# A change to a kernel

A Trainium2 kernel in raw Bass. Each change is traced through the code before it is run; then its result is given, and at the end why.

## The inputs

From the reference program:

~~~python
D_MODEL = 1024
BATCH = 1
SEQ = 1024
DEPTH = 1
DEC_BATCH = 8
DEC_SEQ = 8
PAST_LEN = 256
PAGE_SIZE = 128
HEAD_DIM = 64
N_HEADS = D_MODEL // HEAD_DIM
H_A = (3 * N_HEADS) // 8
G_B = N_HEADS // 4
H_C = N_HEADS - H_A - G_B
W_A = H_A * HEAD_DIM
W_B = G_B * HEAD_DIM
W_C = H_C * HEAD_DIM
MIX_WIDTH = W_A + W_B + W_C
GDN_CONV = 4
GDN_CHUNK = 64
CHUNK = 128
FOX_QBLOCK = 128
D_FF = 2816
FFN_CONV = 3
N_IN = 4 * W_A + 2 * H_A + 2 * W_B + 3 * W_C + H_C
EPS = 1e-6
NEG_INF = -1e30
kernel_name = 'hymba_gdn_gmlp_fox_convffn_step'
~~~

The reference program's inputs, by name, type and shape:

~~~text
x_prompt: float32 [1, 1024, 1024]
x_sample: float32 [8, 8, 1024]
state_gdn_conv: float32 [1, 8, 3, 1152]
state_gdn_S: float32 [1, 8, 6, 64, 64]
cache_fox_k: float32 [1, 20, 128, 6, 64]
cache_fox_v: float32 [1, 20, 128, 6, 64]
cache_fox_logf: float32 [1, 20, 128, 6]
state_ffn_conv: float32 [1, 8, 2, 5632]
page_table: int32 [8, 2]
c_prompt: float32 [1, 1024]
c_sample: float32 [8, 1024]
w_ada: float32 [1, 1024, 6144]
b_ada: float32 [1, 6144]
g_pre_mix: float32 [1, 1024]
g_post_mix: float32 [1, 1024]
g_pre_ffn: float32 [1, 1024]
g_post_ffn: float32 [1, 1024]
w_in: float32 [1, 1024, 3218]
w_out: float32 [1, 1024, 1024]
gdn_conv_w: float32 [1, 4, 1152]
gdn_A_log: float32 [1, 6]
gdn_dt_bias: float32 [1, 6]
gdn_norm_g: float32 [1, 64]
chunk_ln_g: float32 [1, 256]
chunk_ln_b: float32 [1, 256]
chunk_w_s: float32 [1, 4, 128, 128]
chunk_b_s: float32 [1, 4, 128]
fox_f_bias: float32 [1, 6]
w_up: float32 [1, 1024, 5632]
ffn_conv_w: float32 [1, 3, 5632]
w_down: float32 [1, 2816, 1024]
~~~

## The kernel

This version passes the check below. Parts that the changes do not touch are left out, as marked.

~~~python
from contextlib import ExitStack
import concourse.bass as bass
import numpy as np
from concourse import mybir
F32 = mybir.dt.float32
BF16 = mybir.dt.bfloat16
F32R = mybir.dt.float32r
I32 = mybir.dt.int32
ACT = mybir.ActivationFunctionType
ALU = mybir.AluOpType
AX = mybir.AxisListType
P = 128
D = 1024
KD = D // P
SEQ = 1024
NT = SEQ // P
NBATCH = 8
SSEQ = 8
NSAMP = NBATCH * SSEQ
TOK = SEQ + NSAMP
HD = 64
H_A, G_B, H_C = 6, 4, 6
# ... lines 23 to 39 left out
COLS = tuple((c, min(THIRD, TOK - c)) for c in range(0, TOK, THIRD))
REST = SEQ - 2 * THIRD
TM_PARTS = ((W_A, 2 * W_B), (0, W_A), (W_A + 2 * W_B, W_C))
# ... lines 43 to 49 left out
C_CAUS = C_ROW48 + H_C * SSEQ
C_BLK = C_CAUS + SSEQ
C_HALF = C_BLK + NBATCH
C_COMB = C_HALF + 2
C_SEL9 = C_COMB + 5 * H_A
C_END = C_SEL9 + NSEQ
D_SEL = 0
D_LVL = D_SEL + 2 * H_A * P
# ... lines 58 to 64 stand in the diff
    i, j = np.arange(P)[:, None], np.arange(P)[None, :]
    c[:, C_ID:C_ID + P] = i == j
    c[:, C_TRI:C_TRI + P] = j >= i
    c[:, C_TRI8:C_TRI8 + NSAMP] = ((j >= i) & (j // SSEQ == i // SSEQ))[:, :NSAMP]
    for q in range(4):
        for h in range(H_A):
            o = C_PAIR + (h // 2) * P + (h % 2) * HD
            c[32 * q + h, o:o + HD] = 1
# ... lines 73 to 88 left out
R_BETA, R_LNQ, R_LNK, R_LNB, R_GC, R_ND, R_REST = 0, H_A, 2 * H_A, 3 * H_A, 32, 64, 96
COMBINED = (((R_BETA, 1.0),),
            ((R_GC, -1.0), (R_LNK, -0.5)),
            ((R_GC, 1.0), (R_LNB, 1.0), (R_LNK, -0.5)),
            ((R_GC, 1.0), (R_LNQ, -0.5)),
            ((R_REST, 1.0), (R_LNK, -0.5)))
def delta_constants():
    c = np.zeros((P, D_END), np.float32)
# ... lines 97 to 105 stand in the diff
    c[:, D_BD:D_BD + P] = i // 16 == j // 16
    c[:, D_MASK:D_MASK + P] = np.where(j >= i, 0.0, NEG)
    c[:, D_MASK + P:D_MASK + 2 * P] = np.where(j > i, 0.0, NEG)
    i, j = i[:NSAMP], j[:, :NSAMP]
    same = i // SSEQ == j // SSEQ
    c[:NSAMP, D_MASK8:D_MASK8 + NSAMP] = np.where((j >= i) & same, 0.0, NEG)
    c[:NSAMP, D_MASK8 + NSAMP:D_MASK8 + 2 * NSAMP] = np.where((j > i) & same, 0.0, NEG)
    return c
def reset_rows():
    r = np.ones((2 * H_A, TOK), np.float32)
# ... lines 116 to 120 left out
    def __init__(self, eng, sem, base=0):
        self.eng, self.sem, self.base, self.n = eng, sem, base, 0
    def link(self, ins, K=None):
# ... lines 124 to 132 left out
    for sem, n in waits:
        eng.wait_ge(sem, n)
def after(eng, sem, n):
    if not (isinstance(n, int) and n <= 0):
        eng.wait_ge(sem, n)
# ... lines 138 to 143 left out
    def sem(name, ahead=0):
        taken.append(nc.alloc_semaphore(name=name))
        if ahead:
            nc.sync.sem_inc(taken[-1], ahead)
        return taken[-1]
    return sem
def flat(ap):
    return ap.rearrange("p a n -> p (a n)")
# ... lines 152 to 171 left out
def token_projection(nc, ctx, K):
    with ExitStack() as own:
        sem = stage_semaphores(nc, own)
        sb = lambda n, s, d=F32: own.enter_context(nc.sbuf_tensor(n, s, d))
# ... lines 176 to 222 left out
        ln_chain, ln_var, ln_v, ln_r, vln_set, mix_mm, ob_chain, ob_set, gate_set, half_set, ws_set, cv_out = (
            sem("tp_" + n) for n in "ln_chain ln_var ln_v ln_r vln_set mix_mm ob_chain ob_set gate_set half_set ws_set cv_out".split())
# ... lines 225 to 230 left out
        def _(sp):
# ... lines 232 to 239 left out
            def raw_load(r):
                s, i = r // 4, r % 4
                c0, n = TM_PARTS[s]
# ... lines 243 to 245 left out
                sp.dma_start(raw[:, r % 2, :, 0:n], K.w_tm_d[:, 2 * i:2 * i + 2, c0:c0 + n]).then_inc(raw_in[r % 2], 16)
# ... lines 247 to 305 left out
        def _(pool):
# ... lines 307 to 324 left out
            def lo(t):
                pool.wait_ge(hi_set, t + 1)
                pool.tensor_tensor(K.h_lo[:, :, cols(t)], hs[:, :, 0:ROWS[t]], K.h_hi[:, :, cols(t)], ALU.subtract).then_inc(lo_set, 1)
# ... lines 328 to 333 left out
            def split(r):
                s, i = r // 4, r % 4
                n = TM_PARTS[s][1]
                pool.wait_ge(whi_set, r + 1)
                pool.tensor_tensor(weights(s)[:, 1, 2 * i:2 * i + 2], raw[:, r % 2, :, 0:n], weights(s)[:, 0, 2 * i:2 * i + 2],
                                   ALU.subtract).then_inc(wlo_p, 1)
# ... lines 340 to 356 left out
        def _(pe):
# ... lines 358 to 402 left out
            def mix(t):
                n = ROWS[t]
                if t == 0:
                    pe.wait_ge(ws_set, 2)
                pe.wait_ge(vln_set, t + 1)
                after(pe, ob_set, t)
                for g in range(G_B):
                    w = wsT[:, g, :] if n == P else wsT8[:, g, :]
                    last = pe.matmul(psM[0:n, g * HD:(g + 1) * HD], w, uv[0:n, t % 2, W_B + g * HD:W_B + (g + 1) * HD],
                                     start=True, stop=True)
                last.then_inc(mix_mm, 1)
# ... lines 414 to 423 left out
            for k in range(STEPS):
# ... lines 425 to 427 left out
                if 1 <= k <= NTT:
                    mix(k - 1)
# ... lines 430 to 434 left out
        def _(act):
# ... lines 436 to 438 left out
            def norm(t):
# ... lines 440 to 443 left out
                act.activation(xt[0:n, t % 2], xt[0:n, t % 2], ACT.Copy, scale=ss[0:n, t % 2, 2:3]).then_inc(xn_set, 1)
            def collect(g):
                act.wait_ge(mod_mm, 2 * g + 2)
                after(act, comb_mm, g - 1)
                act.activation(part[:, g % 2], psP[:], ACT.Copy).then_inc(part_set, 1)
            def split(r):
                s, i = r // 4, r % 4
                n = TM_PARTS[s][1]
                act.wait_ge(raw_in[r % 2], 16 * (r // 2 + 1))
                if s == 2:
                    act.wait_ge(z_mm, NTT)
                act.activation(weights(s)[:, 0, 2 * i:2 * i + 2], raw[:, r % 2, :, 0:n], ACT.Copy).then_inc(whi_set, 1)
            def hi(t):
                act.wait_ge(h_set, t + 1)
                act.activation(K.h_hi[:, :, cols(t)], hs[:, :, 0:ROWS[t]], ACT.Copy).then_inc(hi_set, 1)
            def result(k):
# ... lines 460 to 468 left out
                else:
                    after(act, v_out[t % 2], 32 * (t // 2))
                    act.activation(vs[0:n, t % 2], z, ACT.Copy).then_inc(z_out, 1)
# ... lines 472 to 491 left out
        def _(dve):
# ... lines 493 to 502 left out
            def split(r):
                s, i = r // 4, r % 4
                n = TM_PARTS[s][1]
                dve.wait_ge(whi_set, r + 1)
                dve.tensor_tensor(weights(s)[:, 1, 2 * i:2 * i + 2], raw[:, r % 2, :, 0:n], weights(s)[:, 0, 2 * i:2 * i + 2],
                                  ALU.subtract).then_inc(wlo_d, 1)
# ... lines 509 to 534 left out
            def layernorm(t):
# ... lines 536 to 540 left out
                ln.link(dve.tensor_scalar(v, v, mv[0:n, 0:1], mv[0:n, 3:4], ALU.subtract, ALU.mult))
                ln.link(dve.tensor_tensor(v, v, lng[0:n], ALU.mult))
                dve.tensor_tensor(v, v, lnb[0:n], ALU.add).then_inc(vln_set, 1)
            def gated(t):
# ... lines 545 to 548 left out
                dve.wait_ge(mix_mm, t + 1)
# ... lines 550 to 578 left out
def feature_projection(nc, ctx, K):
    with ExitStack() as own:
        sem = stage_semaphores(nc, own)
        sb = lambda n, s, d=F32: own.enter_context(nc.sbuf_tensor(n, s, d))
# ... lines 583 to 588 left out
        yb = sb("fp_y", [P, 3, TOK])
        sq = sb("fp_sq", [P, TOK])
        rb = sb("fp_r", [2, TOK])
        ln = sb("fp_ln", [2 * H_A, TOK])
# ... lines 593 to 598 left out
        reset = sb("fp_reset", [P, TOK])
        rowx = sb("fp_rowx", [P, TOK])
        rowe = sb("fp_rowe", [P, TOK])
        logf = sb("fp_logf", [P, TOK])
        ps = [own.enter_context(nc.psum_tensor(f"fp_ps{i}", [P, 3, 512], F32)) for i in range(2)]
# ... lines 604 to 617 left out
        PIECES = ((0, 512), (512, 512), (SEQ, NSAMP))
# ... lines 619 to 621 left out
        def _(sp):
# ... lines 623 to 628 left out
            sp.dma_start(K.vx[0:NSAMP, NT], K.scr_v[SEQ:TOK]).then_inc(v_in, 16)
# ... lines 630 to 659 left out
        def _(pe):
            def norm(a, p):
                c, w = PIECES[p]
# ... lines 663 to 704 left out
            for j in range(PAIRS):
                w = K.cst[32:32 + H_A, C_PAIR + j * P:C_PAIR + (j + 1) * P]
                pe.matmul(psR[:, 16 * j:16 * j + NT], w, K.rows[32:32 + H_A, P - 1:SEQ:P], start=True, stop=True)
                last = pe.matmul(psR[:, 16 * j + 8:16 * j + 16], w, K.rows[32:32 + H_A, SEQ + SSEQ - 1:TOK:SSEQ],
# ... lines 709 to 711 left out
        def _(pool):
# ... lines 713 to 718 left out
            def split(i):
                pool.wait_ge(w_hi_set, i + 1)
                after(pool, fm_mm, i - 1)
                pool.tensor_tensor(w_lo[:, i % 2], wf[:, i % 2], w_hi[:, i % 2], ALU.subtract).then_inc(w_lo_set, 1)
# ... lines 723 to 735 left out
        def _(act):
            act.wait_ge(zero_set, 3)
            def split(i):
                act.wait_ge(w_in[i % 2], 16 * (i // 2 + 1))
                after(act, fm_mm, i - 1)
                act.activation(w_hi[:, i % 2], wf[:, i % 2], ACT.Copy).then_inc(w_hi_set, 1)
            def thirds(dst, bank):
                return ((dst[:, 0:2 * THIRD].rearrange("p (a n) -> p a n", a=2), bank[:, 0:2, 0:THIRD]),
                        (dst[:, 2 * THIRD:SEQ], bank[:, 2, 0:REST]))
            def evict(i):
# ... lines 746 to 749 left out
                for o, z in thirds(zp[:, k, TAPS_A - 1:], ps[1 - k]):
                    act.activation(o, z, ACT.Copy)
                act.activation(zs[:, k, :, TAPS_A - 1:], ps[1 - k][:, 2, REST:REST + NSAMP].rearrange("p (b s) -> p b s", s=SSEQ),
                               ACT.Copy).then_inc(fm_out, 1)
# ... lines 754 to 769 left out
            act.activation(K.rows[0:32, SEQ:TOK], sample[0:32], ACT.Sigmoid)
            for o, z in thirds(x, ps[0]):
                act.activation(o, z, ACT.Identity, bias=bias[:, 0:1])
            chain.link(act.activation(x[:, SEQ:TOK], sample, ACT.Identity, bias=bias[:, 0:1]))
# ... lines 774 to 786 left out
            for c in range(FT_C):
# ... lines 788 to 793 left out
                for o, z in thirds(K.qkc[:, c], ps[i % 2]):
                    act.activation(o, z, ACT.Copy, scale=scale)
                act.activation(K.qkc[:, c, SEQ:TOK], ps[i % 2][:, 2, REST:REST + NSAMP], ACT.Copy, scale=scale).then_inc(fm_out, 1)
# ... lines 797 to 803 left out
        def _(dve):
            dve.wait_ge(small_in, 80)
            def conv(i):
# ... lines 807 to 809 left out
                ys = yb[:, i % 3, SEQ:TOK].rearrange("p (b s) -> p b s", s=SSEQ)
# ... lines 811 to 827 left out
            def norm(a):
                after(dve, r_out, 16 * a)
                for p, (c, w) in enumerate(PIECES):
# ... lines 831 to 840 left out
            chain.link(dve.scalar_tensor_tensor(logf[64:96], x[64:96], 0.0, e[64:96], ALU.min, ALU.subtract))
            chain.link(dve.scalar_tensor_tensor(logf[0:32], x[0:32], 0.0, e[0:32], ALU.min, ALU.subtract))
# ... lines 843 to 849 left out
            dve.tensor_tensor(K.rows[96:96 + H_A, 0:SEQ].rearrange("p (t n) -> p t n", n=P),
                              g[:, :, P - 1:P].broadcast_to([H_A, NT, P]), g, ALU.subtract)
            g = K.rows[r, SEQ:TOK].rearrange("p (t n) -> p t n", n=SSEQ)
            chain.link(dve.tensor_tensor(K.rows[96:96 + H_A, SEQ:TOK].rearrange("p (t n) -> p t n", n=SSEQ),
                                         g[:, :, SSEQ - 1:SSEQ].broadcast_to([H_A, NBATCH, SSEQ]), g, ALU.subtract))
# ... lines 855 to 862 left out
def forgetting_attention(nc, ctx, K):
    with ExitStack() as own:
        sem = stage_semaphores(nc, own)
        sb = lambda n, s, d=F32: own.enter_context(nc.sbuf_tensor(n, s, d))
# ... lines 867 to 916 left out
        def spread(eng, n):
# ... lines 918 to 925 left out
            else:
                eng.activation(dst, src, ACT.Copy).then_inc(pt_act, 1)
        def output(eng, q, hh):
# ... lines 929 to 931 left out
            if eng is nc.scalar:
                eng.wait_ge(pv_mm, 2 * q + hh + 1)
                eng.activation(K.h_hi[at], src, ACT.Copy).then_inc(o_act, 1)
            else:
                eng.wait_ge(o_act, 2 * q + hh + 1)
                eng.tensor_tensor(K.h_lo[at], src, K.h_hi[at], ALU.subtract).then_inc(o_dve, 1)
# ... lines 938 to 976 left out
        def _(pe):
# ... lines 978 to 1045 left out
            pe.matmul(psO[1][0:R, 0:NSAMP], K.cst[64:64 + H_C, C_ROW48:C_ROW48 + R], K.rows[64:64 + H_C, SEQ:TOK], start=True, stop=True)\
# ... lines 1047 to 1058 left out
        def _(act):
# ... lines 1060 to 1067 left out
            def spread_c(b):
                act.wait_ge(ca_t, b + 1)
                after(act, ca_v, b)
                for ps, rows in free:
                    act.activation(ptc[rows, 0:NPAGE], ps[rows, 0:NPAGE * R].rearrange("p (c r) -> p c r", c=NPAGE), ACT.Copy)\
                        .then_inc(ca_pt, 1)
                act.activation(ptc[0:SSEQ, NPAGE], psO[1][0:SSEQ, NPAGE * R:(NPAGE + 1) * R], ACT.Copy).then_inc(ca_pt, 1)
# ... lines 1075 to 1091 left out
            for ps, rows in free:
                act.activation(K.h_hi[rows, 5:8, SEQ:TOK], ps[rows, OUT:512].rearrange("p (j t) -> p j t", j=PAIRS), ACT.Copy)\
                    .then_inc(ca_hi, 1)
        @block.vector
        def _(dve):
# ... lines 1097 to 1115 left out
            def decay_c(b):
                dve.wait_ge(page_in[b % 2], LOADS * (b // 2 + 1))
                chain.link(dve.tensor_tensor_scan(dn[:, b % 2, 0:PAST], one, dn[:, b % 2, 0:PAST], 0.0, ALU.mult, ALU.subtract))
# ... lines 1119 to 1156 left out
            for e, (ps, rows) in enumerate(free):
                dve.wait_ge(ca_hi, e + 1)
                dve.tensor_tensor(K.h_lo[rows, 5:8, SEQ:TOK], ps[rows, OUT:512].rearrange("p (j t) -> p j t", j=PAIRS),
                                  K.h_hi[rows, 5:8, SEQ:TOK], ALU.subtract).then_inc(ca_lo, 1)
def delta_rule(nc, ctx, K):
    with ExitStack() as own:
        sem = stage_semaphores(nc, own)
        sb = lambda n, s, d=F32: own.enter_context(nc.sbuf_tensor(n, s, d))
        H, G3, NP, NG = H_A, 3, NT + 1, (NT + 2) // 2
        SEQ_OF = [NT] + list(range(NT))
        SIZE = [NSAMP] + [P] * NT
# ... lines 1168 to 1177 stand in the diff
        bv = sb("dr_bv", [P, NP, H, HD])
        bm = sb("dr_bm", [96, 2, 16, 16])
        bt = sb("dr_bt", [96, NG, 16, 16])
        btT = sb("dr_btT", [96, 2, 16, 16])
        bx = sb("dr_bx", [96, 256])
        td = sb("dr_td", [P, NP, 2, H, 16])
        T = sb("dr_T", [P, 2, H, P])
        TT = sb("dr_TT", [P, 2, H, P])
        X = sb("dr_X", [P, H, P])
        ot = sb("dr_ot", [P, 2, H, P])
        R = sb("dr_R", [P, H, HD])
        oq = sb("dr_oq", [P, H, HD])
        vn = sb("dr_vn", [P, H, HD])
        osb, oo, sq = (stg[:, k, 2 * PAIRS:FT_A, :].rearrange("p w (a d) -> p (w a) d", a=2) for k in range(3))
        tok = sb("dr_tok", [P, 2, W_A + W_B])
        ss = sb("dr_ss", [P, 3, H])
        mhalf = sb("dr_mhalf", [P, H])
        S = sb("dr_S", [P, PAIRS, HD])
        S2 = sb("dr_S2", [P, PAIRS, HD])
        S0 = sb("dr_S0", [P, PAIRS, NBATCH, HD])
        pick = dc[0:NSAMP, D_SEL:D_SEL + 2 * NBATCH * HD].rearrange("p (w b d) -> p w b d", w=2, b=NBATCH)
        kqT = dc[:, D_SEL + 2 * NBATCH * HD:D_SEL + 2 * NBATCH * HD + PAIRS * 2 * NSAMP].rearrange("p (j w t) -> p j w t", j=PAIRS, w=2)
        bank = [own.enter_context(nc.psum_tensor(f"dr_ps{i}", [P, 512], F32)) for i in range(8)]
# ... lines 1201 to 1206 stand in the diff
        (ex_set, ex0_set, x_mm, x_set, y_mm, t_set, tt_set, tt6_set, kq_mm, r_set, r_chain, oq_set, vn_mm, vn_set, s_mm, o_mm,
         s2_set, s_set, osb_set, sq_set, red_set, rn_chain, rn_set, oo_set, og_set, ot_mm, h_set, hh_set) = (
            sem("dr_" + n) for n in ("ex_set ex0_set x_mm x_set y_mm t_set tt_set tt6_set kq_mm r_set r_chain oq_set vn_mm vn_set s_mm "
                                     "o_mm s2_set s_set osb_set sq_set red_set rn_chain rn_set oo_set og_set ot_mm h_set hh_set").split())
        sk_mm, sk_set, pick_set, st_mm, s0_scaled, s0_set, s_out = (
            sem("dr_" + n) for n in "sk_mm sk_set pick_set st_mm s0_scaled s0_set s_out".split())
        g_in, la_out, la_in = ([sem(f"dr_{n}{k}") for k in range(3)] for n in ("g_in", "la_out", "la_in"))
        m_in, tok_in = ([sem(f"dr_{n}{k}") for k in range(2)] for n in ("m_in", "tok_in"))
# ... lines 1215 to 1223 left out
        def substitute(eng, g):
            nb = H * blocks(GROUP[g][0]) * len(GROUP[g])
# ... lines 1226 to 1230 left out
            for r in range(15):
# ... lines 1232 to 1236 left out
                chain.link(eng.tensor_tensor(rest, rest, x, ALU.subtract))
# ... lines 1238 to 1241 left out
        def _(sp):
            sp.dma_start(dc[:], K.dcst_d).then_inc(dc_in, 16)
            def load(i):
                n, c0 = SIZE[i], START[i]
                after(sp, g_mm, 4 * (i - 2))
                sp.dma_start(stg[:, i % 3, :, 0:n], K.scr_qkv[:, :, c0:c0 + n]).then_inc(g_in[i % 3], 16)
# ... lines 1248 to 1252 left out
            def gather(g):
                after(sp, sub_set, g - 1)
                row = 0
                for i in GROUP[g]:
                    sp.wait_ge(la_out[i % 3], 32 * (i // 3 + 1))
                    nb = H * blocks(i)
                    sp.dma_start(bm[row:row + nb, g % 2], K.la_blocks(i, SIZE[i])).then_inc(m_in[g % 2], 16)
                    row += nb
            def solved(g):
                sp.wait_ge(sub_set, g + 1)
                nb = blocks(GROUP[g][0])
                rows, o = H * nb * len(GROUP[g]), 8 * H * GROUP[g][0]
# ... lines 1265 to 1267 left out
            def spread(g):
                sp.wait_ge(t_out[g], 32)
                for i in GROUP[g]:
                    n, nb = SIZE[i], blocks(i)
                    for w in range(2):
                        src = K.scr_T[w, i, 0:H * nb].rearrange("(h b) (r c) -> h b r c", h=H, r=16)
                        sp.dma_start(td[0:n, i, w], src.rearrange("h b r c -> (b r) h c")).then_inc(td_in[g], 16)
            def again(i):
                n, c0 = SIZE[i], START[i]
# ... lines 1277 to 1283 left out
                sp.dma_start(stg[:, i % 3, 0:2 * PAIRS, 0:n], K.scr_qkv[:, 0:2 * PAIRS, c0:c0 + n]).then_inc(g_in[i % 3], 16)
                for a in (1, 0):
                    sp.dma_start(la[0:n, i % 3, :, a, 0:n], K.la_at(i, n, a)).then_inc(la_in[i % 3], 16)
            def gates(i):
                n, c0 = SIZE[i], START[i]
# ... lines 1289 to 1291 left out
                sp.dma_start(tok[0:n, i % 2], K.scr_tok[c0:c0 + n]).then_inc(tok_in[i % 2], 16)
# ... lines 1293 to 1318 left out
            for i in range(4, NP):
                again(i)
                gates(i - 1)
            gates(NP - 1)
            sp.wait_ge(s0_set, PAIRS)
            sp.dma_start(K.s_S, S0[:]).then_inc(s_out, 16)
            sp.wait_ge(s_set, NP)
            sp.dma_start(K.p_S, S[:]).then_inc(s_out, 16)
            sp.wait_ge(s_out, 32)
        @block.gpsimd
        def _(pool):
            pool.memset(mhalf[:], -0.5).then_inc(init, 1)
            pool.memset(S[:], 0.0).then_inc(s_set, 1)
            pool.memset(bt[:], 0.0).then_inc(bt_init, 1)
            pool.wait_ge(bt_init, 1)
            for g in range(NG):
                pool.memset(bt[:, g].rearrange("p r c -> p (r c)")[:, 0:256:17], 1.0).then_inc(bt_init, 1)
            pool.wait_ge(init, 1)
            pool.wait_ge(dc_in, 16)
            def expand(i, w):
                n, nb = SIZE[i], blocks(i)
                dst = (T, TT)[w][0:n, i % 2, :, 0:n].rearrange("p h (b c) -> p h b c", c=16)
                src = td[0:n, i, w].unsqueeze(2).broadcast_to([n, H, nb, 16])
                mask = dc[0:n, D_BD:D_BD + n].rearrange("p (b c) -> p b c", c=16).unsqueeze(1).broadcast_to([n, H, nb, 16])
                pool.wait_ge(td_in[group_of[i]], 32 * len(GROUP[group_of[i]]))
                return pool.tensor_tensor(dst, src, mask, ALU.mult)
            def masked(i, l):
                mask = dc[:, D_LVL + l * P:D_LVL + (l + 1) * P].unsqueeze(1).broadcast_to([P, H, P])
# ... lines 1347 to 1366 left out
            def gate(i):
# ... lines 1368 to 1370 left out
                pool.tensor_tensor(flat(oo[0:n]), flat(oo[0:n]), tok[0:n, i % 2, 0:W_A], ALU.mult).then_inc(og_set, 1)
# ... lines 1372 to 1395 left out
        @block.tensor
        def _(pe):
            def turn_kv(i):
                n = SIZE[i]
                pe.wait_ge(g_in[i % 3], 16 * (i // 3 + 1))
                for w, ps in ((1, bank_k), (2, bank_v)):
                    after(pe, kv_out, 2 * (i - 1) + w)
# ... lines 1403 to 1410 stand in the diff
                    ps = Q[e, x]
                    pe.matmul(ps[0:n, 0:2 * nh * n], id16[0:n, 0:n], mask[:, 0:2 * nh, :], start=True, stop=False)
                    for y in range(nh):
# ... lines 1414 to 1421 stand in the diff
                n = SIZE[i]
                seen = set()
                for x, y in ((0, 0), (0, 1), (1, 0)):
                    for e in range(2):
                        h, r = 4 * x + 2 * y + e, half[e]
                        b = 2 * x + e
                        if b not in seen:
                            pe.wait_ge(e_set, exp_count(i, b))
                            seen.add(b)
                        ins = pe.matmul(Q[e, x][0:n, 2 * y * n:2 * (y + 1) * n], stg[r, i % 3, PAIRS + h // 2, 0:n],
                                        stg[r, i % 3, h // 2:2 * PAIRS:PAIRS, 0:n], start=True, stop=True)
# ... lines 1433 to 1438 stand in the diff
                decays(i)
                if i + 1 < NP:
                    turn_kv(i + 1)
                grams(i)
            def x_of(i, l, g):
                p = i - 1
                if l == 0:
# ... lines 1446 to 1453 left out
                for x in range(G3):
                    h = 2 * x + g
                    if l < 2:
                        last = pe.matmul(A[g][:, x * P:(x + 1) * P], ot[:, l, h, :], T[:, i % 2, h, :], start=True, stop=True)
                    else:
                        last = pe.matmul(A[g][HD:P, x * HD:(x + 1) * HD], la[0:HD, i % 3, h, 1, HD:P], T[0:HD, i % 2, h, 0:HD],
                                         start=True, stop=True)
                last.then_inc(x_mm, 1)
            def y_of(i, l, g):
# ... lines 1463 to 1468 left out
                if l < 2:
                    for x in range(G3):
                        h = 2 * x + g
                        last = pe.matmul(A[g][:, x * P:(x + 1) * P], TT[:, i % 2, h, :], X[:, h, :], start=True, stop=True)
                    last.then_inc(y_mm, 1)
                for x in range(G3):
                    h = 2 * x + g
                    if l < 2:
                        last = pe.matmul(B[g][:, x * P:(x + 1) * P], X[:, h, :], TT[:, i % 2, h, :], start=True, stop=True)
                    else:
                        last = pe.matmul(B[g][0:HD, x * HD:(x + 1) * HD], X[HD:P, h, 0:HD], TT[HD:P, i % 2, h, HD:P],
# ... lines 1480 to 1495 left out
            def new_values(i):
# ... lines 1497 to 1506 left out
                for h in range(H):
                    last = pe.matmul(ps[0:n, h * HD:(h + 1) * HD], TT[0:n, i % 2, h, 0:n], R[0:n, h, :], start=True, stop=True)
                last.then_inc(vn_mm, 1)
            def outputs(i):
# ... lines 1511 to 1513 left out
                if i:
# ... lines 1515 to 1517 left out
                    for h in range(H):
# ... lines 1519 to 1522 left out
                for h in range(H):
                    last = pe.matmul(ps[0:n, h * HD:(h + 1) * HD], la[0:n, i % 3, h, 0, 0:n], vn[0:n, h, :], start=True, stop=True)
                last.then_inc(o_mm, 1)
            def turn_out(i):
# ... lines 1527 to 1530 left out
                for j in range(PAIRS):
                    pe.transpose(C[0][:, j * n:(j + 1) * n], flat(oo[0:n])[:, j * P:(j + 1) * P], K.ident[0:n, 0:n])
# ... lines 1533 to 1553 left out
            def sample_update():
                n = NSAMP
                pe.wait_ge(oq_set, 1)
                for h in range(H):
                    pe.wait_ge(pick_set, h + 1)
                    last = pe.matmul(C[h // 2][half[h % 2], :], ko[0:n, 0, h, :], flat(pick[:, h % 2]), start=True, stop=True)
# ... lines 1560 to 1591 left out
                    y_of(i + 1, 1, 0)
                turn_out(i - 1)
                if more:
                    y_of(i + 1, 1, 1)
                    x_of(i + 1, 2, 0)
                    x_of(i + 1, 2, 1)
                    y_of(i + 1, 2, 0)
                    y_of(i + 1, 2, 1)
# ... lines 1600 to 1605 stand in the diff
            act.activation(mk16[:, 2:4], dc[:, D_MASK:D_MASK + 2 * P].rearrange("p (a t) -> p a t", a=2), ACT.Copy)
# ... lines 1607 to 1612 stand in the diff
                    act.wait_ge(la_out[i % 3], 32 * (i // 3))
                for b, (e, x, nh) in enumerate(BANK):
                    act.wait_ge(e_mm, 4 * i + b + 1)
                    for y in range(nh):
                        h = 4 * x + 2 * y + e
                        act.activation(la[0:n, i % 3, h, :, 0:n],
                                       Q[e, x][0:n, 2 * y * n:2 * (y + 1) * n].rearrange("p (a t) -> p a t", a=2), ACT.Exp,
                                       bias=K.tm[0:n, t, H + h:H + h + 1]).then_inc(e_set, 1)
            def x_out(i, l, g):
                p = i - 1
                act.wait_ge(x_mm, 6 * p + 2 * l + g + 1)
                if l < 2:
                    ins = act.activation(X[:, g::2, :], A[g][:, 0:G3 * P].rearrange("p (h c) -> p h c", h=G3), ACT.Copy)
                else:
                    ins = act.activation(X[HD:P, g::2, 0:HD], A[g][HD:P, 0:G3 * HD].rearrange("p (h c) -> p h c", h=G3), ACT.Copy)
                ins.then_inc(x_set, 1)
            def tt6(i, g):
                p = i - 1
                act.wait_ge(y_mm, 10 * p + 8 + g + 1)
                act.activation(TT[0:HD, i % 2, g::2, HD:P], B[g][0:HD, 0:G3 * HD].rearrange("p (h c) -> p h c", h=G3), ACT.Copy,
                               scale=-1.0).then_inc(tt6_set, 1)
            def values(i):
# ... lines 1635 to 1637 left out
                if i == 1:
                    act.wait_ge(pick_set, H)
                act.activation(flat(vn[0:n]), (C[2] if i else C[3])[0:n, 0:W_A], ACT.Copy).then_inc(vn_set, 1)
# ... lines 1641 to 1645 left out
            def mixed(i):
                n, c0 = SIZE[i], START[i]
                act.wait_ge(ot_mm, i + 1)
                act.activation(K.h_hi[:, 0:3, c0:c0 + n], C[0][:, 0:3 * n].rearrange("p (j c) -> p j c", j=3), ACT.Copy).then_inc(hh_set, 1)
                act.activation(K.h_hi[:, 3:5, c0:c0 + n], C[1][:, 0:2 * n].rearrange("p (j c) -> p j c", j=2), ACT.Copy).then_inc(hh_set, 1)
            act.wait_ge(sk_mm, 1)
            act.activation(kqT[:], C[0][:, 0:PAIRS * 2 * NSAMP].rearrange("p (j w t) -> p j w t", j=PAIRS, w=2), ACT.Copy)\
# ... lines 1653 to 1682 left out
        def _(dve):
            rc = Chain(dve, r_chain)
            def by_head(ap, n):
                return ap.unsqueeze(2).broadcast_to([n, H, HD])
            def prepare(i):
                n, t = SIZE[i], SEQ_OF[i]
                dve.wait_ge(kv_mm, 2 * i + 1)
                dve.tensor_tensor(ko[0:n, i], bank_k[0:n, 0:W_A].rearrange("p (h d) -> p h d", h=H),
                                  by_head(K.ec[0:n, t, 2 * H:3 * H], n), ALU.mult).then_inc(kv_out, 1)
                dve.wait_ge(kv_mm, 2 * i + 2)
                dve.tensor_tensor(bv[0:n, i], bank_v[0:n, 0:W_A].rearrange("p (h d) -> p h d", h=H),
                                  by_head(K.tm[0:n, t, 0:H], n), ALU.mult).then_inc(kv_out, 1)
                for b, (e, x, nh) in enumerate(BANK):
                    dve.wait_ge(g_mm, 4 * i + b + 1)
                    hs = slice(4 * x + e, 4 * x + 2 * nh, 2)
# ... lines 1698 to 1703 stand in the diff
                p = i - 1
                dve.wait_ge(y_mm, 10 * p + 4 * l + 2 * g + 1)
                a, b = (x[g][:, 0:G3 * P].rearrange("p (h c) -> p h c", h=G3) for x in (A, B))
                dve.tensor_tensor(T[:, i % 2, g::2], T[:, i % 2, g::2], a, ALU.subtract).then_inc(t_set, 1)
                dve.wait_ge(y_mm, 10 * p + 4 * l + 2 * g + 2)
                dve.tensor_tensor(TT[:, i % 2, g::2], TT[:, i % 2, g::2], b, ALU.subtract).then_inc(tt_set, 1)
            def residual(i):
                n, t = SIZE[i], SEQ_OF[i]
                ak, aq = K.ec[0:n, t, 0:H], K.ec[0:n, t, H:2 * H]
# ... lines 1713 to 1718 left out
                else:
                    last = dve.tensor_tensor(R[0:n], C[1][0:n, 0:W_A].rearrange("p (h d) -> p h d", h=H), by_head(ak, n), ALU.mult)
                rc.link(last)
                dve.tensor_tensor(R[0:n], bv[0:n, i], R[0:n], ALU.subtract).then_inc(r_set, 1)
# ... lines 1723 to 1726 left out
                else:
                    last = dve.tensor_tensor(oq[0:n], C[2][0:n, 0:W_A].rearrange("p (h d) -> p h d", h=H), by_head(aq, n), ALU.mult)
# ... lines 1729 to 1734 left out
            def out(i):
# ... lines 1736 to 1740 left out
                dve.tensor_tensor(flat(osb[0:n]), flat(oq[0:n]), (C[2] if i else C[3])[0:n, 0:W_A], ALU.add).then_inc(osb_set, 1)
            def mixed(i):
                n, c0 = SIZE[i], START[i]
                for w, (a, b) in enumerate(((0, 3), (3, 5))):
                    dve.wait_ge(hh_set, 2 * i + w + 1)
                    dve.tensor_tensor(K.h_lo[:, a:b, c0:c0 + n], C[w][:, 0:(b - a) * n].rearrange("p (j c) -> p j c", j=b - a),
                                      K.h_hi[:, a:b, c0:c0 + n], ALU.subtract).then_inc(h_set, 1)
# ... lines 1748 to 1751 left out
            def sums(i):
# ... lines 1753 to 1755 left out
                dve.tensor_reduce(ss[0:n, 0], sq[0:n], AX.X, ALU.add).then_inc(red_set, 1)
# ... lines 1757 to 1761 left out
            for h in range(H):
# ... lines 1763 to 1791 left out
def output_projection(nc, ctx, K):
    with ExitStack() as own:
        sem = stage_semaphores(nc, own)
        sb = lambda n, s, d=F32: own.enter_context(nc.sbuf_tensor(n, s, d))
# ... lines 1796 to 1836 left out
        def _(pool):
# ... lines 1838 to 1847 left out
            def lo(t):
                pool.wait_ge(hi_set, t + 1)
                pool.tensor_tensor(K.h_lo[:, :, cols(t)], hf[:, :, 0:ROWS[t]], K.h_hi[:, :, cols(t)], ALU.subtract).then_inc(lo_set, 1)
# ... lines 1851 to 1881 left out
        def _(act):
            def step(t):
# ... lines 1884 to 1891 left out
                act.activation(xn[0:n, k], x1[0:n, k], ACT.Copy, scale=ss[0:n, k, 6:7]).then_inc(xn_set, 1)
            def hi(t):
                act.wait_ge(h2_set, t + 1)
                act.activation(K.h_hi[:, :, cols(t)], hf[:, :, 0:ROWS[t]], ACT.Copy).then_inc(hi_set, 1)
            for kk in range(KD):
                act.wait_ge(raw_in[kk % 2], 16 * (kk // 2 + 1))
                act.activation(wo[:, 0, kk], raw[:, kk % 2], ACT.Copy).then_inc(whi_set, 1)
# ... lines 1899 to 1906 left out
        def _(dve):
            for kk in range(KD):
                dve.wait_ge(whi_set, kk + 1)
                dve.tensor_tensor(wo[:, 1, kk], raw[:, kk % 2], wo[:, 0, kk], ALU.subtract).then_inc(wlo_set, 1)
# ... lines 1911 to 1942 left out
def ffn_up(nc, ctx, K, yT):
    with ExitStack() as own:
        sem = stage_semaphores(nc, own)
        sb = lambda n, s, d=F32: own.enter_context(nc.sbuf_tensor(n, s, d))
# ... lines 1947 to 1953 left out
        cb = sb("fu_cb", [P, TOK])
# ... lines 1955 to 1957 left out
        ps = [own.enter_context(nc.psum_tensor(f"fu_ps{i}", [P, 3, 512], F32)) for i in range(2)]
# ... lines 1959 to 2002 left out
        def _(pool):
            for k in range(2):
                pool.memset(zp[:, k, 0:TAPS_F - 1], 0.0).then_inc(zero_set, 1)
            def split(i, k):
                pool.wait_ge(w_hi_set, i + 1)
                after(pool, mm, i - 1)
                pool.tensor_tensor(w_lo[:, k], wu[:, k], w_hi[:, k], ALU.subtract).then_inc(w_lo_set, 1)
            def tile(i, k):
# ... lines 2011 to 2015 left out
                pool.tensor_copy(flat(pst[:, bass.ds(i, 1)]), zp[:, k, SEQ:SEQ + TAPS_F - 1]).then_inc(copied, 1)
# ... lines 2017 to 2029 left out
        def _(act):
            act.wait_ge(zero_set, 2)
            def split(i, k):
                act.wait_ge(w_in[k], 8 * (i - k) + 16)
                after(act, mm, i - 1)
                act.activation(w_hi[:, k], wu[:, k], ACT.Copy).then_inc(w_hi_set, 1)
            def evict(i, k):
# ... lines 2037 to 2039 left out
                act.activation(zp[:, k, TAPS_F - 1:TAPS_F - 1 + 2 * THIRD].rearrange("p (a n) -> p a n", a=2),
                               ps[k][:, 0:2, 0:THIRD], ACT.Copy)
                act.activation(zp[:, k, TAPS_F - 1 + 2 * THIRD:], ps[k][:, 2, 0:REST], ACT.Copy)
                act.activation(zs[:, k, :, TAPS_F - 1:], ps[k][:, 2, REST:REST + NSAMP].rearrange("p (b s) -> p b s", s=SSEQ),
                               ACT.Copy).then_inc(out, 1)
            def gelu(j):
                act.wait_ge(conv_set, 2 * j + 2)
                act.activation(flat(yT[:, bass.ds(j, 1)]), flat(yT[:, bass.ds(j, 1)]), ACT.Gelu_apprx_tanh).then_inc(gelu_set, 1)
# ... lines 2048 to 2059 left out
        def _(dve):
            dve.wait_ge(small_in, 32)
            def conv(j, k):
# ... lines 2063 to 2065 left out
                yp = flat(y[:, :, 0:SEQ])
                ys = y[:, :, SEQ:TOK].rearrange("p a (b s) -> p (a b) s", s=SSEQ)
                dve.wait_ge(out, i + 1)
                dve.wait_ge(halo, i + 1)
                for tap in range(TAPS_F):
                    w = flat(cw[:, bass.ds(i, 1), tap:tap + 1])
# ... lines 2072 to 2083 left out
            def pair(j):
# ... lines 2085 to 2088 left out
                y = flat(yT[:, bass.ds(j, 1)])
# ... lines 2090 to 2093 left out
def ffn_down(nc, ctx, K, yT):
    with ExitStack() as own:
        sem = stage_semaphores(nc, own)
        sb = lambda n, s, d=F32: own.enter_context(nc.sbuf_tensor(n, s, d))
# ... lines 2098 to 2112 left out
        ps = [own.enter_context(nc.psum_tensor(f"fd_ps{i}", [P, D], F32)) for i in range(TP)]
# ... lines 2114 to 2160 left out
        def _(pool):
            pool.memset(mhalf[:], -0.5).then_inc(half_set, 1)
            pool.wait_ge(half_set, 1)
            def part(f, k, g, p):
                w = width(p)[0]
                after(pool, mm, g - 1)
                pool.tensor_copy(y_hi[:, k, 0:w], flat(yT[:, bass.ds(f, 1), p * W:p * W + w])).then_inc(y_hi_set, 1)
# ... lines 2168 to 2202 left out
        def _(act):
            def part(f, k, g, p):
                act.wait_ge(w_in[k], 8 * (g - k) + 16)
                after(act, mm, g - 1)
                act.activation(w_hi[:, k], wd[:, k], ACT.Copy).then_inc(w_hi_set, 1)
# ... lines 2208 to 2224 left out
        def _(dve):
            def part(f, k, g, p):
# ... lines 2227 to 2229 left out
                dve.tensor_tensor(y_lo[:, k, 0:w], flat(yT[:, bass.ds(f, 1), p * W:p * W + w]), y_hi[:, k, 0:w], ALU.subtract)
                dve.wait_ge(w_hi_set, g + 1)
                dve.tensor_tensor(w_lo[:, k], wd[:, k], w_hi[:, k], ALU.subtract).then_inc(lo_set, 1)
# ... lines 2233 to 2249 left out
def build(nc, A, O):
    K = Kernel()
    with ExitStack() as ctx:
        sb = lambda stack, n, s, d=F32, side="left": stack.enter_context(nc.sbuf_tensor(n, s, d, side=side))
        sem = lambda n: ctx.enter_context(nc.semaphore(n))
        K.x, K.cT, K.w_ada, K.b_ada, K.cst_d, K.gpre_d = A["x"], A["cT"], A["w_ada"], A["b_ada"], A["cst"], A["gpre"]
        K.dcst_d = A["dcst"]
        K.w_tm_d, K.gn_d, K.lng_d, K.lnb_d, K.wsT_d, K.wsT8_d, K.bs_d = (A[n] for n in "w_tm gn lng lnb wsT wsT8 bs".split())
        K.w_fm_d, K.gprev_d, K.gconv_d, K.bias_d, K.reset_d = (A[n] for n in "w_fm gprev gconv bias reset".split())
        K.page_table, K.ckT, K.cv, K.clf, K.s0_d = (A[n] for n in "page_table ckT cv clf s0".split())
        K.w_out_d, K.gpost_d, K.w_up_d, K.fprev_d, K.fconv_d, K.w_down_d = (
            A[n] for n in "w_out gpost w_up fprev fconv w_down".split())
        K.y, K.v_out, K.chunk_v, K.p_gconv, K.s_gconv, K.k_out, K.logf_out, K.p_S, K.s_S, K.p_fconv, K.s_fconv = (
            O[n] for n in "y v chunk_v p_gconv s_gconv k logf p_S s_S p_fconv s_fconv".split())
        K.scr = nc.dram_tensor("scr_mod", (NSEQ, 6 * D), F32).ap()
        K.scr_x = nc.dram_tensor("scr_x1", (TOK, D), F32).ap()
        K.scr_tok = nc.dram_tensor("scr_tok", (TOK, W_A + W_B), F32).ap()
        K.scr_qkv = nc.dram_tensor("scr_qkv", (P, FT_A, TOK), F32).ap()
        scr_la = nc.dram_tensor("scr_la", (NT + 1, 2, H_A * (P * P + P)), F32).ap()
        K.la_at = lambda i, n, a: head_squares(scr_la[i, a], n)
        K.la_blocks = lambda i, n: diagonal_blocks(scr_la[i, 1], n)
        K.scr_T = nc.dram_tensor("scr_T", (2, NT + 1, 8 * H_A, 256), F32).ap()
        K.scr_v = nc.dram_tensor("scr_v", (TOK, W_C), F32).ap()
        K.scr_nd = nc.dram_tensor("scr_nd", (H_C, SEQ), F32).ap()
        K.cst_in = sem("cst_in")
        with ExitStack() as mixer, ExitStack() as up:
            K.h_hi, K.h_lo = (sb(up, n, [P, KD, TOK], F32R) for n in ("h_hi", "h_lo"))
# ... lines 2277 to 2283 left out
            with ExitStack() as mix:
                K.rows = sb(mix, "rows", [P, TOK])
                K.tm = sb(mix, "tm", [P, NT + 1, 5 * H_A])
                K.ec = sb(mix, "ec", [P, NT + 1, 3 * H_A])
                K.gl = sb(mix, "gl", [P, PAIRS, 16])
                with ExitStack() as group_c:
                    K.vx = sb(group_c, "vx", [P, NT + 1, W_C])
                    K.qkc = sb(group_c, "qkc", [P, FT_C, TOK])
# ... lines 2292 to 2296 left out
            with ExitStack() as ffn:
                yT = sb(ffn, "yT", [P, KF, TOK], side="right")
# ... lines 2299 to 2306 left out
    rows = ap[0:H_A * (n // 16) * step].rearrange("(q x) -> q x", x=step)[:, 0:16 * n]
    return rows.rearrange("q (r y) -> q r y", r=16)[:, :, 0:16]
OUTS = {
    "y": (TOK, D), "v": (TOK, W_C), "chunk_v": (NSAMP, W_B), "p_gconv": (P, FT_A, TAPS_A - 1),
    "s_gconv": (P, FT_A, NBATCH, TAPS_A - 1), "k": (P, PAIRS, TOK), "logf": (H_C, TOK), "p_S": (P, PAIRS, HD),
    "s_S": (P, PAIRS, NBATCH, HD), "p_fconv": (P, 2 * KF, TAPS_F - 1), "s_fconv": (P, 2 * KF, NBATCH, TAPS_F - 1),
}
def kernel(**inputs):
# ... lines 2315 to 2318 left out
    part = lambda v: v.reshape(-1, P).T
# ... lines 2320 to 2329 left out
    bs[:, 0], bs[:NSAMP, 1] = a["chunk_b_s"][0].T, np.tile(a["chunk_b_s"][0][:, :SSEQ].T, (NBATCH, 1))
# ... lines 2331 to 2333 left out
    before = lambda s: np.ascontiguousarray(s.reshape(*s.shape[:2], -1, P).transpose(3, 2, 0, 1))
# ... lines 2335 to 2369 left out
    rows = lambda v: v.transpose(2, 1, 0).reshape(1, 1, v.shape[2], -1)
    srows = lambda v: v.transpose(2, 3, 1, 0).reshape(1, NBATCH, v.shape[3], -1)
    back = lambda v: v.reshape(*v.shape[:-1], KF, 2, P).swapaxes(-3, -2).reshape(v.shape)
    k = r["k"].transpose(2, 1, 0).reshape(TOK, H_C, HD)
    v = r["v"].reshape(TOK, H_C, HD)
    lf = r["logf"].T
# ... lines 2376 to 2386 left out
~~~

## The check

Each version is built for the chip and then run in the instruction-level simulator with its race detector on. The run must end, and the outputs must be finite and agree with the reference within bounds. A version can fail by a data race, a semaphore race, a deadlock, NaN or inf, wrong values, a read of memory that it has not written, or a refusal by the build. The simulator fills memory that was never written with NaN and refuses most reads of bytes that still belong to an earlier tile.

## Change 1, to the kernel above

~~~diff
--- before.py
+++ after.py
@@ -58,7 +58,8 @@
 D_BD = D_LVL + 2 * P
 D_MASK = D_BD + P
 D_MASK8 = D_MASK + 2 * P
-D_END = D_MASK8 + 2 * NSAMP
+D_MIX = D_MASK8 + 2 * NSAMP
+D_END = D_MIX + 2 * H_A
 def constants():
     c = np.zeros((P, C_END), np.float32)
     c[:, C_MASK:C_MASK + P] = np.where(np.arange(P)[None, :] <= np.arange(P)[:, None], 0.0, NEG)
@@ -97,9 +98,11 @@
     i, j = np.arange(P)[:, None], np.arange(P)[None, :]
     for h in range(H_A):
         for a, terms in enumerate((COMBINED[3], COMBINED[2])):
+            for q in range(3):
+                o = D_SEL + (2 * h + a) * P
+                c[32 * q + 2 * h + a, o:o + P] = 1
             for r, w in terms:
-                o = D_SEL + (2 * h + a) * P
-                c[r + h, o:o + P] = w
+                c[r + h, D_MIX + 2 * h + a] = w
     for n in range(2):
         s = 16 << n
         c[:, D_LVL + n * P:D_LVL + (n + 1) * P] = ((j // s) % 2 == 1) & (i // s == j // s - 1)
@@ -1168,10 +1171,14 @@
         START = [t * P for t in SEQ_OF]
         GROUP = [[0]] + [[2 * g - 1, 2 * g] for g in range(1, NG)]
         BANK = ((0, 0, 2), (1, 0, 2), (0, 1, 1), (1, 1, 1))
+        SPLIT = 64 + 2 * H
+        PIECES = ((SEQ, NSAMP), (0, 512), (512, 512))
         dc = sb("dr_cst", [P, D_END])
         id16 = sb("dr_id16", [P, P], BF16)
         mk16 = sb("dr_mk16", [P, 4, P], BF16)
         mk8 = sb("dr_mk8", [NSAMP, 4, NSAMP], BF16)
+        parts = sb("dr_parts", [SPLIT, TOK], BF16)
+        mid = sb("dr_mid", [2 * H, 512], BF16)
         stg = sb("dr_stg", [P, 3, FT_A, P])
         la = sb("dr_la", [P, 3, H, 2, P])
         ko = sb("dr_ko", [P, NP, H, HD])
@@ -1201,6 +1208,10 @@
         Q = {(0, 0): bank[0], (1, 0): bank[1], (0, 1): bank[2], (1, 1): bank[3]}
         bank_k, bank_v = bank[4], bank[5]
         A, B = bank[0:2], bank[2:4]
+        mixed_in = (bank[0], bank[6], bank[7])
+        sel16 = flat(X[0:SPLIT]).bitcast(BF16).rearrange("p (x t) -> p x t", x=2 * H)
+        less = flat(T[0:2 * H, 1])
+        mix_mm, sel_set, p_hi, p_less, p_mid, p_lo, p_out = (sem("dr_" + n) for n in "mix_mm sel_set p_hi p_less p_mid p_lo p_out".split())
         C = bank[4:8]
         (dc_in, s0_in, init, m16_set, kv_mm, kv_out, e_mm, e_set, g_mm, la_set, sub_chain, sub_set, bt_init) = (
             sem("dr_" + n) for n in "dc_in s0_in init m16_set kv_mm kv_out e_mm e_set g_mm la_set sub_chain sub_set bt_init".split())
@@ -1403,8 +1414,17 @@
                     for j in range(PAIRS):
                         last = pe.transpose(ps[0:n, j * P:(j + 1) * P], stg[:, i % 3, w * PAIRS + j, 0:n], K.ident)
                     last.then_inc(kv_mm, 1)
+            def mix(p):
+                c, w = PIECES[p]
+                pe.matmul(mixed_in[p][0:2 * H, 0:w], dc[:, D_MIX:D_MIX + 2 * H], K.rows[:, c:c + w], start=True, stop=True).then_inc(mix_mm, 1)
             def decays(i):
                 n, c0 = SIZE[i], START[i]
+                if i == 0:
+                    pe.wait_ge(sel_set, 1)
+                if i in (0, 1, 5):
+                    pe.wait_ge(p_out, (1, 2, 2, 2, 2, 3)[i])
+                    pe.wait_ge(p_lo, (1, 2, 2, 2, 2, 3)[i])
+                    pe.wait_ge(p_hi, (1, 2, 2, 2, 2, 3)[i])
                 mask = mk16 if n == P else mk8
                 for b, (e, x, nh) in enumerate(BANK):
                     after(pe, la_set, 4 * (i - 1) + b + 1)
@@ -1414,8 +1434,7 @@
                         h = 4 * x + 2 * y + e
                         for a in range(2):
                             c = (2 * y + a) * n
-                            o = D_SEL + (2 * h + a) * P
-                            last = pe.matmul(ps[0:n, c:c + n], dc[:, o:o + n], K.rows[:, c0:c0 + n], start=False,
+                            last = pe.matmul(ps[0:n, c:c + n], sel16[:, 2 * h + a, 0:n], parts[:, c0:c0 + n], start=False,
                                              stop=(y == nh - 1 and a == 1))
                     last.then_inc(e_mm, 1)
             def grams(i):
@@ -1433,6 +1452,8 @@
                         if (x, y) != (0, 0):
                             ins.then_inc(g_mm, 1)
             pe.wait_ge(dc_in, 16)
+            for p in range(3):
+                mix(p)
             pe.wait_ge(m16_set, 1)
             turn_kv(0)
             for i in range(NP):
@@ -1600,6 +1621,12 @@
             turn_out(NP - 1)
         @block.scalar
         def _(act):
+            def high(p):
+                c, w = PIECES[p]
+                act.wait_ge(mix_mm, p + 1)
+                act.activation(parts[0:2 * H, c:c + w], mixed_in[p][0:2 * H, 0:w], ACT.Copy).then_inc(p_hi, 1)
+                act.wait_ge(p_mid, p + 1)
+                act.activation(parts[32:32 + 2 * H, c:c + w], mid[:, 0:w], ACT.Copy).then_inc(p_out, 1)
             act.wait_ge(dc_in, 16)
             act.activation(id16[:], K.ident, ACT.Copy)
             act.activation(mk16[:, 0:2], dc[:, D_MASK:D_MASK + 2 * P].rearrange("p (a t) -> p a t", a=2), ACT.Copy)
@@ -1607,6 +1634,10 @@
             act.activation(mk8[:, 0:2], dc[0:NSAMP, D_MASK8:D_MASK8 + 2 * NSAMP].rearrange("p (a t) -> p a t", a=2), ACT.Copy)
             act.activation(mk8[:, 2:4], dc[0:NSAMP, D_MASK8:D_MASK8 + 2 * NSAMP].rearrange("p (a t) -> p a t", a=2), ACT.Copy)\
                 .then_inc(m16_set, 1)
+            high(0)
+            act.activation(sel16[:], dc[0:SPLIT, D_SEL:D_SEL + 2 * H * P].rearrange("p (x t) -> p x t", x=2 * H), ACT.Copy).then_inc(sel_set, 1)
+            high(1)
+            high(2)
             for i in range(NP):
                 n, t = SIZE[i], SEQ_OF[i]
                 if i >= 3:
@@ -1698,6 +1729,17 @@
                     d = la[0:n, i % 3, hs, :, 0:n]
                     dve.tensor_tensor(d, Q[e, x][0:n, 0:2 * nh * n].rearrange("p (h a t) -> p h a t", h=nh, a=2), d, ALU.mult)\
                         .then_inc(la_set, 1)
+            def split(p):
+                c, w = PIECES[p]
+                dve.wait_ge(p_hi, p + 1)
+                dve.tensor_tensor(less[:, 0:w], mixed_in[p][0:2 * H, 0:w], parts[0:2 * H, c:c + w], ALU.subtract).then_inc(p_less, 1)
+                dve.wait_ge(p_less, p + 1)
+                after(dve, p_out, p)
+                dve.tensor_copy(mid[:, 0:w], less[:, 0:w]).then_inc(p_mid, 1)
+                dve.wait_ge(p_mid, p + 1)
+                dve.tensor_tensor(parts[64:SPLIT, c:c + w], less[:, 0:w], mid[:, 0:w], ALU.subtract).then_inc(p_lo, 1)
+            for p in range(3):
+                split(p)
             for i in range(NP):
                 prepare(i)
             def t_of(i, l, g):
~~~

### Trace

1. The hunks, in order.
 - Constants: `D_MIX` adds 2*6 = 12 columns; `D_END` grows by 12.
 - `delta_constants`: the `D_SEL` blocks become one-hot rows at 32q+2h+a for q = 0, 1, 2. The weights move to `D_MIX`.
 - Allocation: `parts` [76, 1088] BF16 and `mid` [12, 512] BF16 are added.
 - Views and semaphores: `mixed_in` is banks 0, 6, 7; `sel16` lies over X; `less` lies over T slot 1; seven semaphores are added.
 - PE: `mix(p)` is added, `decays` gets new waits, and its matmul operands become `sel16` and `parts`.
 - ACT: `high(p)` and the `sel16` copy. DVE: `split(p)`, before `prepare`.

2. Arithmetic of the constants. For h = 0, a = 0 the one-hot rows are 0, 32, 64; for h = 5, a = 1 they are 11, 43, 75, below SPLIT = 64+12 = 76. `D_MIX` column 2h+a holds w at row r+h for each term, the same weights as the old block. The selector sums three parts, so high+mid+low restores the mixed row. The algebra holds for the named rows.

3. View shapes. `X[0:76]` flattens to 6*128 = 768 fp32, which bitcasts to 1536 bf16 = 12*128. `T[0:12, 1]` flattens to 768 fp32, and 512 are used. PIECES widths are 64, 512, 512, so each mix output fits one 2 KiB bank. All of these fit.

4. Does the pipeline deadlock? For p = 0, `mix` raises `mix_mm` to 1 and ACT writes the high part (`p_hi` 1). DVE writes `less` (`p_less` 1), skips `after(dve, p_out, 0)`, and writes `mid` (`p_mid` 1). ACT copies mid (`p_out` 1) while DVE writes low (`p_lo` 1). ACT copies `sel16` (`sel_set` 1). For p = 1, ACT gives `p_hi` 2 and DVE waits `p_out` ≥ 1, already met. For p = 2 the values are 3, 3 and `p_out` ≥ 2. PE issues all three mixes before any decay wait. No cycle appears.

5. Which pieces does `decays` need? i = 0 reads columns 1024..1087, piece 0, and waits for 1. i = 1 reads 0..127, piece 1, and waits for 2; i = 4 ends at 511, still piece 1. i = 5 starts at 512 and waits for 3; i = 8 ends at 1023. The tuple indexed by i gives (1, 2, ..., 3) correctly.

6. Bank conflicts. In each mixed bank ACT reads first and DVE reads after `p_hi`; ACT's next PSUM access is in another bank. Before PE rewrites bank 0 in `decays(0)`, it waits for `p_hi` 1 and `p_lo` 1. DVE waited for `p_less` before producing `p_lo`, so both readers are done. Banks 6 and 7 are drained by the waits at i = 5, while `turn_kv` uses banks 4 and 5. The bank question closes on those waits.

7. Reuse of `mid` and `less`. The second `mid` write is preceded by `after(dve, p_out, p)`, covering the ACT reader. DVE's own earlier reads precede it on the strict FIFO queue that the Trainium skill describes in its PSUM page. T slot 1 first gets data from the pool's `expand(1, w)` through `td_in`, downstream of `la_out` and hence of the DVE work after `split(2)`. X is first rewritten after `x_mm`, issued behind every decay matmul on PE. Neither overlay shows an early overwrite.

8. Engine rules. `dve.tensor_tensor(less, ...)` takes one PSUM input. The low subtraction has both SBUF inputs at partition 0 and its output at 64. ACT writes start at 0 and 32. Both matmul operands are bf16, 76 rows from partition 0. The space growth is 2176+1024+48 = 3248 bytes per partition; the total cannot be formed because neighbouring allocations are left out.

9. Who writes `parts` before its first read? The reader of all its rows is `pe.matmul(ps[0:n, c:c + n], sel16[:, 2 * h + a, 0:n], parts[:, c0:c0 + n], ...)`. The slice `parts[:, ...]` covers partitions 0..75. Writers: `parts[0:2 * H, ...]` gives 0..11, `parts[32:32 + 2 * H, ...]` gives 32..43, `parts[64:SPLIT, ...]` gives 64..75. Partitions 12..31 and 44..63 have no writer: 40 of 76 rows.

10. Is there a memset? The name `parts` is new with this diff, so every writer must appear in a + line, and none is a memset or a full copy. The pool's printed memsets touch `mhalf`, `S`, `bt`. Partition ranges do not grow by themselves either: an ACT write to 12 partitions touches 12. The gap stays open.

11. Do the selector's zeros protect? `sel16` is fully written from `dc[0:SPLIT, ...]`, with zeros in rows 12..31 and 44..63. The matmul still contracts all 76 rows, so the operand bytes are read. Zero times NaN is NaN, and this would reach every decay column of Q. If the bytes belong to an earlier stage's freed tensor, they still hold another tensor's data; fp32 bits viewed as bf16 can also decode to NaN or inf. The `D_SEL` zeros therefore close nothing.

12. Was the old form exposed likewise? It read `K.rows[:, ...]` over all 128 partitions, and `mix` still does, with that buffer filled in the earlier stage. The new buffer has no such filling, so the exposure is new.

13. Weighing. Ordering, banks, counts and views hold as printed. The fault in steps 9 to 11 occurs on every schedule, at the first selector matmul of `decays(0)`. It should be met as a read of bytes never written under that name or still belonging to an earlier tensor. A NaN from the same bytes is the second way it could be reported.

Verdict before the run: it reads memory that it has not written, or goes out of bounds (chance of passing: 4 in 100).

### Result

The version failed with a data race.

~~~text
RaceCondition: Single-core race (core 0)
WRITE(dr_T) without proper synchronization with prior op READ(dr_T) which is DVE instruction #646, but this WRITE is only synchronized with DVE instructions through #645.
Prior Instruction I-8644 : DVE TensorTensor wait:S[dr_p_mid]>=1 out=[dt.bfloat16@dr_parts_set+70656:[[1088, 12], [1, 64]]] in=[dt.float32@dr_T_set+768:[[1536, 12], [1, 64]], dt.bfloat16@dr_mid_set:[[512, 12], [1, 64]]] op=AluOpType.subtract  update:S[dr_p_lo]++1
Current Instruction I-8646 : DVE TensorTensor wait:S[dr_p_hi]>=2 out=[dt.float32@dr_T_set+768:[[1536, 12], [1, 512]]] in=[dt.float32@dr_ps6_set:[[512, 12], [1, 512]], dt.bfloat16@dr_parts_set:[[1088, 12], [1, 512]]] op=AluOpType.subtract  update:S[dr_p_less]++1
~~~

## Trying a fix

The write, I-8646, is `less` in `split(1)`: it waits for `dr_p_hi` 2 and writes `dr_T+768`. The prior reader, I-8644, DVE #646, is the low subtraction of `split(0)`, which increments `dr_p_lo`. `split(1)` is ordered only through #645, the `mid` copy, by `p_mid` 1; nothing waits for `p_lo`. Queue order, which step 7 relied on, is no completion order. The added `less` line set it off. The repair needs `p_lo` at p before `less` is overwritten; placed there, it also orders the next `mid` write after DVE's own read of `mid`. Separately, steps 9 to 11 hold: 40 rows of `parts` have no writer. The pool can clear them whole, and ACT must wait before its first write to `parts`.

~~~diff
--- before.py
+++ after.py
@@ -1212,5 +1212,6 @@
         sel16 = flat(X[0:SPLIT]).bitcast(BF16).rearrange("p (x t) -> p x t", x=2 * H)
         less = flat(T[0:2 * H, 1])
-        mix_mm, sel_set, p_hi, p_less, p_mid, p_lo, p_out = (sem("dr_" + n) for n in "mix_mm sel_set p_hi p_less p_mid p_lo p_out".split())
+        mix_mm, sel_set, p_zero, p_hi, p_less, p_mid, p_lo, p_out = (
+            sem("dr_" + n) for n in "mix_mm sel_set p_zero p_hi p_less p_mid p_lo p_out".split())
         C = bank[4:8]
         (dc_in, s0_in, init, m16_set, kv_mm, kv_out, e_mm, e_set, g_mm, la_set, sub_chain, sub_set, bt_init) = (
@@ -1341,4 +1342,5 @@
             pool.memset(mhalf[:], -0.5).then_inc(init, 1)
             pool.memset(S[:], 0.0).then_inc(s_set, 1)
+            pool.memset(parts[:], 0.0).then_inc(p_zero, 1)
             pool.memset(bt[:], 0.0).then_inc(bt_init, 1)
             pool.wait_ge(bt_init, 1)
@@ -1635,4 +1637,5 @@
             act.activation(mk8[:, 2:4], dc[0:NSAMP, D_MASK8:D_MASK8 + 2 * NSAMP].rearrange("p (a t) -> p a t", a=2), ACT.Copy)\
                 .then_inc(m16_set, 1)
+            act.wait_ge(p_zero, 1)
             high(0)
             act.activation(sel16[:], dc[0:SPLIT, D_SEL:D_SEL + 2 * H * P].rearrange("p (x t) -> p x t", x=2 * H), ACT.Copy).then_inc(sel_set, 1)
@@ -1733,4 +1736,5 @@
                 c, w = PIECES[p]
                 dve.wait_ge(p_hi, p + 1)
+                after(dve, p_lo, p)
                 dve.tensor_tensor(less[:, 0:w], mixed_in[p][0:2 * H, 0:w], parts[0:2 * H, c:c + w], ALU.subtract).then_inc(p_less, 1)
                 dve.wait_ge(p_less, p + 1)
~~~

Waiting for `p_lo` 1 and 2 orders both reuses of `less` and `mid` after the low subtractions; those counts come from DVE's own earlier pieces, so no cycle forms. The pool's clear precedes ACT's first write through `p_zero`, and the DVE and PE accesses follow through `p_hi`. One more semaphore is taken. What remains is a fault hidden in the overlays over X or T, or in left-out lines that use banks 6 and 7; the printed order makes that the smaller risk. Chance of passing: 84 in 100.

The patched version passed the check.

The run confirms both mends together; neither was run alone, and no chip was used. "nothing waits for `p_lo`" is false: `decays` on PE does, for i = 0, 1 and 5; no line of `split` did. The patch cures the fault and fills the unwritten rows. It also adds an order: `high(0)` now waits for a pool clear of all of `parts`, including the 36 rows that ACT and DVE write anyway.

## Why change 1 failed

The rule that decides the case comes from the message: in this checker, queue order on DVE does not order a write after an earlier read. A wait or an explicit drain before the write must cover the reader's completion, directly or through an increment that is itself ordered after it. Before the repair only PE waited for `p_lo`, so these lines had nothing but the queue between them.

On the chip this pair was likely safe already. By the Trainium skill's Vector page, a held instruction starts only when every earlier Vector instruction has finished, and one is held when its SBUF output starts in another quadrant than the last. The low part is written from partition 64, `less` from partition 0. The page calls this a model.

The trace in hindsight. Step 7 went wrong: "DVE's own earlier reads precede it on the strict FIFO queue". It took queue order as completion order for the checker. For `less` it examined only the later `expand` writer, never the next trip of `split` itself. Its closing "Neither overlay shows an early overwrite" is therefore false for `less`.

Step 4 showed that `p_hi` 2 does not need `p_lo` 1, yet was used only to exclude deadlock.

Step 13 repeated the error in "Ordering, banks, counts and views hold as printed", which is false for the ordering of `less`, and ranked the gap in `parts` first. The race is in the DVE code before `prepare` and is equally independent of data. The gap of steps 9 to 11 is real in the code. The patched version removes it with `pool.memset(parts[:], 0.0)`, ordered by `act.wait_ge(p_zero, 1)` and, for DVE, through `p_hi`. What that gap alone would have reported was not run.

To carry over. When a loop reuses a scratch buffer on one Vector queue, trace the next trip's first write back through its semaphores and check that they cover the last reader of the previous trip, since this checker does not accept queue order for it.
